# A change to a kernel

A Trainium2 kernel in Tile for eight cores. Each change is traced through the code before it is run; then its result is given, and at the end why.

## The inputs

From the reference program:

~~~python
D_MODEL = 2048
BATCH = 1
SEQ = 256
DEPTH = 2
HEAD_DIM = 128
ROPE_THETA = 10000.0
NORM_EPS = 1e-6
A_HEADS = 8
A_WIDTH = A_HEADS * HEAD_DIM
DIL_CONFIGS = ((128, 1), (512, 4), (2048, 16))
B_HEADS = 4
B_VDIM = 2 * HEAD_DIM
B_WIDTH = B_HEADS * B_VDIM
Q_BLOCK = 128
C_HEADS = D_MODEL // HEAD_DIM
C_WIDTH = C_HEADS * HEAD_DIM
MOBA_BLOCK = 256
MOBA_TOPK = 3
MOBA_Q_CHUNK = 16
AB_IN = 3 * A_WIDTH + 3 * B_WIDTH + (A_WIDTH + B_WIDTH)
C_IN = 4 * C_WIDTH
N_AB = (DEPTH + 1) // 2
N_C = DEPTH // 2
kernel_name = "hybrid_dilated_diff_moba_gated"
_drawn_inputs = setup_float32
def setup_float32(seed: int = 0) -> dict:
    key = jax.random.key(0)
    ks = jax.random.split(key, 10)
    f32 = jnp.float32
    x = jax.random.normal(ks[0], (BATCH, SEQ, D_MODEL), f32)
    norm_ab = 1.0 + 0.02 * jax.random.normal(ks[1], (N_AB, D_MODEL), f32)
    w_in_ab = jax.random.normal(ks[2], (N_AB, D_MODEL, AB_IN), f32) * D_MODEL ** -0.5
    w_out_ab = jax.random.normal(ks[3], (N_AB, A_WIDTH + B_WIDTH, D_MODEL), f32) * (A_WIDTH + B_WIDTH) ** -0.5
    lam_ab = 0.1 * jax.random.normal(ks[4], (N_AB, 4, HEAD_DIM), f32)
    subln_ab = 1.0 + 0.02 * jax.random.normal(ks[5], (N_AB, B_VDIM), f32)
    norm_c = 1.0 + 0.02 * jax.random.normal(ks[6], (N_C, D_MODEL), f32)
    w_in_c = jax.random.normal(ks[7], (N_C, D_MODEL, C_IN), f32) * D_MODEL ** -0.5
    w_out_c = jax.random.normal(ks[8], (N_C, C_WIDTH, D_MODEL), f32) * C_WIDTH ** -0.5
    final_norm = 1.0 + 0.02 * jax.random.normal(ks[9], (D_MODEL,), f32)
    return {"x": x, "norm_ab": norm_ab, "w_in_ab": w_in_ab, "w_out_ab": w_out_ab,
            "lam_ab": lam_ab, "subln_ab": subln_ab, "norm_c": norm_c, "w_in_c": w_in_c,
            "w_out_c": w_out_c, "final_norm": final_norm}
def setup_float32(seed=0):
    import zlib
    import numpy as np
    out = dict(_drawn_inputs(seed))
    spreads = {}
    factors = {'norm_ab': 4.14, 'subln_ab': 8.0, 'norm_c': 8.0, 'final_norm': 2.788}
    for name, (base, spread) in spreads.items():
        noise = np.random.default_rng([zlib.crc32(name.encode()), seed]).standard_normal(out[name].shape)
        drawn = base * np.exp(spread * noise) if base else spread * noise
        out[name] = __import__('jax').numpy.asarray(drawn.astype(out[name].dtype))
    for name, factor in factors.items():
        out[name] = (out[name] * factor).astype(out[name].dtype)
    return out
def setup_inputs():
    return {k: jnp.asarray(v).astype(jnp.bfloat16) for k, v in setup_float32(0).items()}
~~~

## The kernel

This version passes the check below.

~~~python
import math
import numpy as np
import concourse.bass as bass
from concourse import mybir
BF = mybir.dt.bfloat16
F32 = mybir.dt.float32
H = mybir.dt.float16
ALU = mybir.AluOpType
ACTF = mybir.ActivationFunctionType
AX = mybir.AxisListType
NEG = -1.0e30
def input_shard_spec():
    return {}
def _tables():
    i = np.arange(128)[:, None]
    j = np.arange(128)[None, :]
    diag_rel = i - j
    off_rel = 128 + i - j
    def mult(rel):
        n = ((rel >= 0) & (rel <= 128)).astype(np.float64)
        n += (rel >= 0) & (rel % 4 == 0)
        n += (rel >= 0) & (rel % 16 == 0)
        return n
    with np.errstate(divide="ignore"):
        a_off, a_diag = (np.where(mult(r) > 0, np.log(mult(r)), NEG) for r in (off_rel, diag_rel))
    causal = np.where(diag_rel >= 0, 0.0, NEG)
    off = np.stack([a_off, np.zeros((128, 128))])
    diag = np.stack([a_diag, causal])
    mask = np.concatenate([off, diag], 2).astype(np.float32)
    inv = 1.0 / (10000.0 ** (np.arange(0, 128, 2, dtype=np.float64) / 128))
    ang = np.arange(256, dtype=np.float64)[None, :] * inv[:, None]
    s = 128.0 ** -0.25
    com = np.concatenate([np.cos(ang) * s, np.sin(ang) * s], 1).astype(np.float32)
    sc = np.zeros((2, 128, 8), np.float32)
    sc[0, :, 0] = 1.0
    sc[1, :, 1] = -1.0
    sc[0, :, 6] = 0.5
    sc[1, :, 2] = 0.5 * (1.0 - (0.8 - 0.6 * math.exp(0.0)))
    sc[1, :, 3] = 1.0 / 256
    sc[0, :, 4] = 1.0
    sc[1, :, 4] = 1e-6
    sc[1, :, 5] = 1.0
    return mask, com, sc
def kernel(tc, ins, outs):
    nc = tc.nc
    x = ins["x"]
    out = outs[0]
    w_ab, wo_ab, w_c, wo_c = ins["w_in_ab"], ins["w_out_ab"], ins["w_in_c"], ins["w_out_c"]
    lam_init = 0.8 - 0.6 * math.exp(0.0)
    mask_np, com_np, sc_np = _tables()
    mask_t = nc.inline_tensor(mask_np, name="t_mask")
    com_t = nc.inline_tensor(com_np, name="t_com")
    sc_t = nc.inline_tensor(sc_np, name="t_sc")
    V, S, T, G = nc.vector, nc.scalar, nc.tensor, nc.gpsimd
    ET = mybir.EngineType
    with tc.sbuf_pool(name="cst", bufs=1) as cst, tc.sbuf_pool(name="wk", bufs=2) as wk, tc.psum_pool(
        name="pm", bufs=4
    ) as pm, tc.psum_pool(name="ps", bufs=3) as ps, tc.psum_pool(name="pd", bufs=1) as pd, tc.manual_schedule(
        engines={ET.PE, ET.Activation, ET.DVE, ET.Pool}
    ):
        def ptile(shape, dt=F32, big=False):
            if big:
                return pm.tile(shape, dt, name="pmt", tag="pm")
            return ps.tile(shape, dt, name="pst", tag="ps")
        v16 = cst.tile([16, 128], BF, name="v16")
        v8 = cst.tile([8, 128], BF, name="v8")
        xt = cst.tile([128, 2, 2048], BF, name="xt")
        wab = [cst.tile([128, 16, 256], BF, name=f"wab{i}") for i in range(4)]
        wcc = [cst.tile([128, 16, 256], BF, name=f"wcc{i}") for i in range(4)]
        woab = cst.tile([128, 16, 256], BF, name="woab")
        wocc = cst.tile([128, 16, 256], BF, name="wocc")
        com = cst.tile([128, 512], F32, name="com")
        mask = cst.tile([128, 512], F32, name="mask")
        sc = cst.tile([128, 8], F32, name="sc")
        xown = cst.tile([128, 2, 256], BF, name="xown")
        gfin = cst.tile([128, 256], BF, name="gfin")
        nc.sync.dma_start(out=v16[:], in_=ins["norm_ab"][0].rearrange("(k p) -> k p", p=128))
        xr = x[0].rearrange("(b p) d -> p b d", p=128)
        for q in range(4):
            (nc.sync if q else nc.scalar).dma_start(out=xt[:, :, 512 * q : 512 * q + 512], in_=xr[:, :, 512 * q : 512 * q + 512])
        pid = nc.sync.partition_id()
        cls = nc.sync.snap(pid // 4)
        c256 = nc.sync.snap(pid * 256)
        hist = []
        def wload(tile_, src, q, depth=None):
            d = nc.sync.dma_start(
                out=tile_[:, 4 * q : 4 * q + 4, :], in_=src.rearrange("(k p) n -> p k n", p=128)[:, 4 * q : 4 * q + 4, :]
            )
            if depth:
                tc.add_manual_dep(
                    d.ins,
                    hist[-depth].ins.name,
                    mybir.DependencyInfo(mybir.DependencyClass.Sync, mybir.DependencyReason.DATA),
                    reason="keep the DMA queue short",
                )
            hist.append(d)
        offs_ab = [cls * 2048 + c256, cls * 2048 + c256 + 1024, cls * 2048 + c256 + 2048, c256 + 6144]
        srcs_ab = [w_ab[0][:, bass.ds(nc.sync.snap(o), 256)] for o in offs_ab]
        srcs_c = [w_c[0][:, bass.ds(nc.sync.snap(c256 + 2048 * g), 256)] for g in range(4)]
        for q in range(4):
            wload(wab[0], srcs_ab[0], q)
            if q == 1:
                nc.sync.dma_start(out=com[0:64], in_=com_t[:, :])
        for q in range(4):
            wload(wab[1], srcs_ab[1], q)
        nc.sync.dma_start(out=sc[:], in_=sc_t[bass.ds(cls, 1)].rearrange("a p n -> (a p) n"))
        nc.sync.dma_start(out=v8[0:2, :], in_=ins["norm_c"][0][bass.ds(c256, 256)].rearrange("(k p) -> k p", p=128))
        nc.sync.dma_start(out=v8[2:4, :], in_=ins["subln_ab"][0].rearrange("(k p) -> k p", p=128))
        nc.sync.dma_start(out=v8[4:8, :], in_=ins["lam_ab"][0])
        for q in range(4):
            wload(wab[2], srcs_ab[2], q)
        nc.sync.dma_start(out=mask[:, 0:256], in_=mask_t[bass.ds(cls, 1)].rearrange("a p n -> (a p) n"))
        for q in range(4):
            wload(wab[3], srcs_ab[3], q)
        nc.sync.dma_start(out=xown[:], in_=x[0][:, bass.ds(c256, 256)].rearrange("(b p) d -> p b d", p=128))
        nc.sync.dma_start(out=gfin[:], in_=ins["final_norm"][bass.ds(c256, 256)].partition_broadcast(128))
        so_ab = wo_ab[0][:, bass.ds(c256, 256)]
        so_c = wo_c[0][:, bass.ds(c256, 256)]
        for q in range(4):
            wload(woab, so_ab, q)
        for q in range(4):
            wload(wcc[0], srcs_c[0], q)
        for g in (1, 2, 3):
            for q in range(4):
                wload(wcc[g], srcs_c[g], q, 3)
        for q in range(4):
            wload(wocc, so_c, q, 3)
        warm = cst.tile([128, 512], BF, name="warm")
        idf = cst.tile([128, 128], F32, name="idf")
        idb = cst.tile([128, 128], BF, name="idb")
        idh = cst.tile([128, 128], H, name="idh")
        onesf = cst.tile([128, 128], F32, name="onesf")
        onesb = cst.tile([128, 1], BF, name="onesb")
        mhalf = cst.tile([128, 2], F32, name="mhalf")
        V.memset(warm[:], 0.0)
        V.memset(mask[:, 256:512], 0.0)
        G.memset(onesf[:], 1.0)
        G.affine_select(idf[:], onesf[:], [[-1, 128]], ALU.is_equal, 0.0, base=0, channel_multiplier=1)
        G.affine_select(mask[:, 384:512], mask[:, 384:512], [[-1, 128]], ALU.is_ge, NEG, base=0, channel_multiplier=1)
        V.memset(onesb[:], 1.0)
        V.memset(mhalf[:], -0.5)
        V.tensor_copy(idb[:], idf[:])
        V.tensor_copy(idh[:], idf[:])
        dm = pd.tile([128, 512], F32, name="dm")
        def keep_warm(n):
            for _ in range(n):
                T.matmul(dm[:], lhsT=warm[:, 0:128], rhs=warm[:], start=True, stop=True)
        gab = cst.tile([128, 16], F32, name="gab")
        xg = cst.tile([128, 16, 256], H, name="xg")
        ssx = cst.tile([128, 2, 4], F32, name="ssx")
        def squares(q):
            for b in range(2):
                junk = wk.tile([128, 512], BF, name="junk")
                S.activation(junk[:], xt[:, b, 512 * q : 512 * q + 512], ACTF.Square, accum_out=ssx[:, b, q : q + 1])
        keep_warm(6)
        p0 = ptile([128, 16], BF)
        T.transpose(p0[:], v16[:], idb[0:16, 0:16])
        V.tensor_copy(gab[:], p0[:])
        squares(0)
        for q in range(4):
            for h in range(2):
                pt = ptile([128, 2, 256], BF)
                for k in range(2):
                    for b in range(2):
                        c0 = 512 * q + 256 * h + 128 * k
                        T.transpose(pt[:, k, 128 * b : 128 * b + 128], xt[:, b, c0 : c0 + 128], idb[:])
                for k in range(2):
                    kk = 4 * q + 2 * h + k
                    V.tensor_scalar(xg[:, kk, :], pt[:, k, :], gab[:, kk : kk + 1], None, ALU.mult)
        for q in range(1, 4):
            squares(q)
        G.tensor_copy(com[64:128], com[0:64])
        G.tensor_scalar(com[0:64, 256:512], com[0:64, 256:512], -1.0, None, ALU.mult)
        cosT, sinT = com[:, 0:256], com[:, 256:512]
        tab = [cst.tile([128, 3, 2, 128], F32, name=f"tab{i}") for i in range(2)]
        rcol = [cst.tile([128, 2], F32, name=f"rcol{i}") for i in range(2)]
        def rstd(ss, layer, bs):
            n = len(bs)
            rc = rcol[layer][:, bs[0] : bs[0] + n]
            ms = wk.tile([128, n], F32, name=f"ms{layer}")
            V.tensor_scalar(ms[:], ss, 1.0 / 2048, 1e-6, ALU.mult, ALU.add)
            G.tensor_tensor(rc, ms[:], mhalf[:, 0:n], ALU.pow)
            dg = wk.tile([128, n, 128], F32, name=f"dg{layer}")
            for i in range(n):
                V.tensor_scalar(dg[:, i, :], idf[:], rc[:, i : i + 1], None, ALU.mult)
            return dg
        def tables(dg, layer, bs):
            n = len(bs)
            pr = ptile([128, n, 128])
            T.matmul(pr[:], lhsT=onesf[:], rhs=dg[:], start=True, stop=True)
            t = tab[layer][:, :, bs[0] : bs[0] + n, :]
            prf = pr[:].rearrange("p n t -> p (n t)")
            tok = slice(128 * bs[0], 128 * (bs[0] + n))
            V.tensor_tensor(t[:, 0].rearrange("p n t -> p (n t)"), prf, cosT[:, tok], ALU.mult)
            V.tensor_tensor(t[:, 1].rearrange("p n t -> p (n t)"), prf, sinT[:, tok], ALU.mult)
            S.copy(t[:, 2].rearrange("p n t -> p (n t)"), prf)
        def rope(psq, cr, sr, dst, add):
            t1 = wk.tile([128, 2, 128], F32, name="t1")
            t2 = wk.tile([128, 2, 128], F32, name="t2")
            V.tensor_tensor(t1[:], psq, cr, ALU.mult)
            V.tensor_tensor(t2[0:64], psq[64:128], sr[0:64], ALU.mult)
            V.tensor_tensor(t2[64:128], psq[0:64], sr[64:128], ALU.mult)
            add.tensor_tensor(dst, t1[:], t2[:], ALU.add)
        def scores(b, qk):
            nj = 128 * (b + 1)
            sp = ptile([128, 2, nj])
            for s in range(2):
                for jb in range(b + 1):
                    T.matmul(sp[:, s, 128 * jb : 128 * jb + 128], lhsT=qk[b][:, s], rhs=qk[jb][:, 2 + s], start=True, stop=True)
            return sp
        def softmax(b, sp, msk, lam):
            nj = 128 * (b + 1)
            neg = wk.tile([128, 2, nj], F32, name=f"neg{b}")
            nm = wk.tile([128, 2], F32, name="nm")
            den = wk.tile([128, 2], F32, name="den")
            pp = wk.tile([128, 2, nj], H, name=f"pp{b}")
            for s in range(2):
                V.tensor_tensor_reduce(
                    neg[:, s], sp[:, s], msk[:, 128 * (1 - b) : 256], -1.0, 3.0e38, ALU.add, ALU.min, nm[:, s : s + 1]
                )
                S.activation(pp[:, s], neg[:, s], ACTF.Exp, bias=nm[:, s : s + 1], scale=-1.0, accum_out=den[:, s : s + 1])
            rd = wk.tile([128, 2], F32, name="rd")
            V.reciprocal(rd[:], den[:])
            pn = wk.tile([128, 2, nj], H, name=f"pn{b}")
            V.tensor_scalar(pn[:, 0], pp[:, 0], rd[:, 0:1], None, ALU.mult)
            if lam is not None:
                V.tensor_scalar(pn[:, 1], pp[:, 1], rd[:, 1:2], lam[:], ALU.mult, ALU.mult)
            else:
                V.tensor_scalar(pn[:, 1], pp[:, 1], rd[:, 1:2], None, ALU.mult)
            return pn
        def ptrans(b, pn, cross):
            ptp = ptile([128, 2, b + 1, 128])
            for hh in range(2):
                for jb in range(b + 1):
                    o = ptp[:, hh, jb, :]
                    js = slice(128 * jb, 128 * jb + 128)
                    T.matmul(o, lhsT=pn[:, hh, js], rhs=idh[:], start=True, stop=cross is None)
                    if cross is not None:
                        T.matmul(o, lhsT=pn[:, 1 - hh, js], rhs=cross[:], start=False, stop=True)
            pts = wk.tile([128, 2, b + 1, 128], H, name=f"pts{b}")
            S.copy(pts[:], ptp[:])
            return pts
        def pv(b, pts, vs):
            po = ptile([128, 2, 128])
            for hh in range(2):
                for jb in range(b + 1):
                    T.matmul(
                        po[:, hh, :], lhsT=vs[jb][:, 128 * hh : 128 * hh + 128], rhs=pts[:, hh, jb, :], start=jb == 0, stop=jb == b
                    )
            return po
        def proj(rhs, w, f, n, pt=None):
            pt = pt if pt is not None else ptile([128, n], big=True)[:]
            for k in range(16):
                T.matmul(pt, lhsT=w[:, k, 128 * f : 128 * f + 128], rhs=rhs(k), start=k == 0, stop=k == 15)
            return pt
        def vmm(pvt, lhs, w, ks):
            for k in ks:
                T.matmul(pvt[:], lhsT=lhs(k), rhs=w[:, k, :], start=k == 0, stop=k == 15)
        def vout(pvt, rc, tag):
            vs = cst.tile([128, 256], H, name=f"v{tag}")
            S.activation(vs[:], pvt[:], ACTF.Copy, scale=rc)
            return vs
        def gate_in(pz, rb):
            zs = wk.tile([128, 128], F32, name="zs", bufs=4)
            V.tensor_tensor(zs[:], pz, rb, ALU.mult)
            return zs
        def gate_th(zs):
            th = wk.tile([128, 128], F32, name="th", bufs=4)
            S.activation(th[:], zs[:], ACTF.Tanh, scale=0.5)
            return th
        def gate_out(zs, th, dst):
            V.scalar_tensor_tensor(dst, th[:], 1.0, zs[:], ALU.add, ALU.mult)
        yab_r = [cst.tile([128, 8, 256], H, name=f"yabr{b}") for b in range(2)]
        x1_r = [cst.tile([128, 8, 258], H, name=f"x1r{b}") for b in range(2)]
        yc0_r = cst.tile([128, 8, 256], H, name="yc0r")
        yc1_r = [cst.tile([128, 8, 128], H, name=f"yc1r{f}") for f in range(2)]
        x20_r = cst.tile([128, 8, 258], BF, name="x20r")
        x21_r = [cst.tile([128, 8, 130], BF, name=f"x21r{f}") for f in range(2)]
        bufs = (*yab_r, *x1_r, yc0_r, *yc1_r, x20_r, *x21_r)
        with tc.collective(replica_groups=[list(range(8))], shared_outs=[t[:] for t in bufs], sems=len(bufs)) as cc:
            nsem = iter(cc.sems)
            def allgather(dst, src):
                sem = next(nsem)
                inc = cc.remote_dma_broadcast_einops(dst[:], src[:], remote_sem=sem, repeat="R p f -> S p R f")
                cc.wait_inc(sem, inc, acquire=[dst[:]])
            xa = lambda k: xg[:, k, :]
            xb = [lambda k, b=b: xg[:, k, 128 * b : 128 * b + 128] for b in range(2)]
            pq = [ptile([128, 2, 128], big=True) for f in range(2)]
            def q_mm(ks):
                for k in ks:
                    for f in range(2):
                        T.matmul(
                            pq[f][:], lhsT=wab[0][:, k, 128 * f : 128 * f + 128], rhs=xg[:, k, :], start=k == 0, stop=k == 15
                        )
            q_mm(range(12))
            ssc = wk.tile([128, 2], F32, name="ssc")
            V.tensor_reduce(ssc[:], ssx[:], AX.X, ALU.add)
            dga = rstd(ssc[:], 0, [0, 1])
            q_mm(range(12, 16))
            tables(dga, 0, [0, 1])
            qka = cst.tile([128, 4, 2, 128], F32, name="qka")
            qk = [qka[:, :, b, :] for b in range(2)]
            def k_proj(b):
                pk = ptile([128, 2, 128], big=True)
                for f in range(2):
                    proj(xb[b], wab[1], f, 128, pk[:, f])
                return pk
            def k_rope(b, pk):
                cr, sr = (tab[0][:, i, b].unsqueeze(1).to_broadcast([128, 2, 128]) for i in range(2))
                rope(pk[:], cr, sr, qka[:, 2:4, b], V)
            for f in range(2):
                rope(pq[f][:], tab[0][:, 0], tab[0][:, 1], qka[:, f], G)
            pk = k_proj(0)
            k_rope(0, pk)
            pk = ptile([128, 2, 128], big=True)
            proj(xb[1], wab[1], 0, 128, pk[:, 0])
            sp0 = scores(0, qk)
            proj(xb[1], wab[1], 1, 128, pk[:, 1])
            vc = cst.tile([128, 8], F32, name="vc")
            lp = wk.tile([128, 2], F32, name="lp")
            le = wk.tile([128, 2], F32, name="le")
            lamA = cst.tile([128, 1], F32, name="lamA")
            gsub = cst.tile([128, 2], F32, name="gsub")
            beta = cst.tile([128, 1], BF, name="beta")
            dx = cst.tile([128, 128], H, name="dx")
            p1 = ptile([128, 8], BF)
            T.transpose(p1[:], v8[:], idb[0:8, 0:8])
            V.tensor_copy(vc[:], p1[:])
            G.tensor_scalar(beta[:], onesf[:, 0:1], sc[:, 3:4], None, ALU.mult)
            G.tensor_scalar(dx[:], idf[:], sc[:, 5:6], None, ALU.mult)
            V.tensor_tensor(lp[:, 0:1], vc[:, 4:5], vc[:, 5:6], ALU.mult)
            V.tensor_tensor(lp[:, 1:2], vc[:, 6:7], vc[:, 7:8], ALU.mult)
            pv0 = ptile([128, 256], big=True)
            vmm(pv0, xb[0], wab[2], range(4))
            pl = ptile([128, 2])
            T.matmul(pl[:], lhsT=onesf[:], rhs=lp[:], start=True, stop=True)
            S.activation(le[:], pl[:], ACTF.Exp)
            V.tensor_tensor(lamA[:], le[:, 0:1], le[:, 1:2], ALU.subtract)
            V.tensor_scalar(lamA[:], lamA[:], lam_init, None, ALU.add)
            V.tensor_scalar(lamA[:], lamA[:], sc[:, 1:2], sc[:, 0:1], ALU.mult, ALU.add)
            V.tensor_scalar(gsub[:], vc[:, 2:4], sc[:, 2:3], sc[:, 6:7], ALU.mult, ALU.add)
            pn0 = softmax(0, sp0, mask[:, 0:256], lamA)
            k_rope(1, pk)
            vmm(pv0, xb[0], wab[2], range(4, 16))
            va = [vout(pv0, rcol[0][:, 0:1], "a0")]
            def ab_tail(po):
                sq = wk.tile([128, 2, 128], BF, name="sq")
                S.activation(sq[:], po[:], ACTF.Square)
                return sq
            def ab_og(po, gz):
                og = wk.tile([128, 2, 128], F32, name="og")
                for hh in range(2):
                    V.scalar_tensor_tensor(og[:, hh, :], po[:, hh, :], gsub[:, hh : hh + 1], gz[:, hh, :], ALU.mult, ALU.mult)
                return og
            def ab_send(sq):
                pss = ptile([128, 1])
                for hh in range(2):
                    T.matmul(pss[:], lhsT=sq[:, hh, :], rhs=beta[:], start=hh == 0, stop=hh == 1)
                ms = wk.tile([128, 1], F32, name="msn")
                V.tensor_scalar(ms[:], pss[:], sc[:, 4:5], None, ALU.add)
                rs = wk.tile([128, 1], F32, name="rsn")
                G.tensor_tensor(rs[:], ms[:], mhalf[:, 0:1], ALU.pow)
                dg = wk.tile([128, 128], F32, name="dgn")
                V.tensor_scalar(dg[:], idf[:], rs[:], None, ALU.mult)
                return dg
            def ab_send2(b, og, dg):
                rs = ptile([128, 128])
                T.matmul(rs[:], lhsT=onesf[:], rhs=dg[:], start=True, stop=True)
                yt = wk.tile([128, 256], H, name="yt")
                V.tensor_tensor(
                    yt[:].rearrange("p (f t) -> p f t", f=2), og[:], rs[:].unsqueeze(1).to_broadcast([128, 2, 128]), ALU.mult
                )
                allgather(yab_r[b], yt)
            def gates(pz, rb):
                gz = wk.tile([128, 2, 128], F32, name="gz")
                zs = [gate_in(pz[f], rb) for f in range(2)]
                th = [gate_th(zs[f]) for f in range(2)]
                for f in range(2):
                    gate_out(zs[f], th[f], gz[:, f])
                return gz
            rb = [tab[0][:, 2, b] for b in range(2)]
            pz = [ptile([128, 128], big=True) for f in range(2)]
            def z0_mm(ks):
                for k in ks:
                    for f in range(2):
                        T.matmul(
                            pz[f][:], lhsT=wab[3][:, k, 128 * f : 128 * f + 128], rhs=xb[0](k), start=k == 0, stop=k == 15
                        )
            pts0 = ptrans(0, pn0, dx)
            z0_mm(range(6))
            po = pv(0, pts0, va)
            sq = ab_tail(po)
            z0_mm(range(6, 10))
            dgn = ab_send(sq)
            z0_mm(range(10, 16))
            gz = gates([p[:] for p in pz], rb[0])
            og = ab_og(po, gz)
            pv1 = ptile([128, 256], big=True)
            vmm(pv1, xb[1], wab[2], range(4))
            ab_send2(0, og, dgn)
            vmm(pv1, xb[1], wab[2], range(4, 16))
            va.append(vout(pv1, rcol[0][:, 1:2], "a1"))
            sp1 = scores(1, qk)
            pn1 = softmax(1, sp1, mask[:, 0:256], lamA)
            pz1 = [proj(xb[1], wab[3], 0, 128)]
            x1b = [cst.tile([128, 2, 128], H, name=f"x1b{b}") for b in range(2)]
            def outproj(b, fill):
                pay = cst.tile([128, 258], H, name=f"x1p{b}")
                sq = wk.tile([128, 2, 128], BF, name="sqx")
                pxs = []
                for f in range(2):
                    px = ptile([128, 128], big=True)
                    pxs.append(px)
                    T.matmul(px[:], lhsT=xown[:, b, 128 * f : 128 * f + 128], rhs=idb[:], start=True, stop=False)
                    for k in range(16):
                        T.matmul(
                            px[:],
                            lhsT=woab[:, k, 128 * f : 128 * f + 128],
                            rhs=yab_r[b][:, k // 2, 128 * (k % 2) : 128 * (k % 2) + 128],
                            start=False,
                            stop=k == 15,
                        )
                    S.activation(sq[:, f], px[:], ACTF.Square)
                    if f == 0:
                        V.tensor_scalar(pay[:, 0:128], px[:], vc[:, 0:1], None, ALU.mult)
                    else:
                        S.activation(pay[:, 128:256], px[:], ACTF.Copy, scale=vc[:, 1:2])
                fill()
                pss = ptile([128, 1])
                for f in range(2):
                    T.matmul(pss[:], lhsT=sq[:, f, :], rhs=onesb[:], start=f == 0, stop=f == 1)
                pb = pay[:, 256:258].bitcast(BF)
                V.tensor_copy(pb[:, 0:1], pss[:])
                V.tensor_tensor(pb[:, 1:2], pss[:], pb[:, 0:1], ALU.subtract)
                allgather(x1_r[b], pay)
                for f in range(2):
                    S.copy(x1b[b][:, f], pxs[f][:])
            def fill0():
                pz1.append(proj(xb[1], wab[3], 1, 128))
            outproj(0, fill0)
            pts = ptrans(1, pn1, dx)
            gz = gates(pz1, rb[1])
            po = pv(1, pts, va)
            sq = ab_tail(po)
            dgn = ab_send(sq)
            og = ab_og(po, gz)
            keep_warm(4)
            ab_send2(1, og, dgn)
            xc = [lambda k, b=b: x1_r[b][:, k // 2, 128 * (k % 2) : 128 * (k % 2) + 128] for b in range(2)]
            qkc = [cst.tile([128, 4, 128], H, name=f"qkc{b}") for b in range(2)]
            rbc = [tab[1][:, 2, b] for b in range(2)]
            def c_qk(b, hook=None):
                ssc = wk.tile([128, 1], F32, name="sscc")
                V.tensor_reduce(ssc[:], x1_r[b][:, :, 256:258].bitcast(BF), AX.XY, ALU.add)
                dgc = rstd(ssc[:], 1, [b])
                cr, sr = (tab[1][:, i, b].unsqueeze(1).to_broadcast([128, 2, 128]) for i in range(2))
                pk = ptile([128, 2, 128], big=True)
                proj(xc[b], wcc[1], 0, 128, pk[:, 0])
                if hook:
                    hook()
                proj(xc[b], wcc[1], 1, 128, pk[:, 1])
                tables(dgc, 1, [b])
                rope(pk[:], cr, sr, qkc[b][:, 2:4], V)
                pq = ptile([128, 2, 128], big=True)
                for f in range(2):
                    proj(xc[b], wcc[0], f, 128, pq[:, f])
                rope(pq[:], cr, sr, qkc[b][:, 0:2], V)
            def c_v(b):
                pvt = ptile([128, 256], big=True)
                vmm(pvt, xc[b], wcc[2], range(16))
                return vout(pvt, rcol[1][:, b : b + 1], f"c{b}")
            def c_y(po, f, gz, dst):
                V.scalar_tensor_tensor(dst, po, 0.5, gz[:, f], ALU.mult, ALU.mult)
            c_qk(0)
            vcl = []
            outproj(1, lambda: vcl.append(c_v(0)))
            sp = scores(0, qkc)
            pn = softmax(0, sp, mask[:, 256:512], None)
            pz = [proj(xc[0], wcc[3], f, 128) for f in range(2)]
            gz0 = gates(pz, rbc[0])
            pts = ptrans(0, pn, None)
            def c0_out():
                po = pv(0, pts, vcl)
                yt = cst.tile([128, 256], H, name="ytc0")
                for f in range(2):
                    c_y(po[:, f], f, gz0, yt[:, 128 * f : 128 * f + 128])
                allgather(yc0_r, yt)
            c_qk(1, c0_out)
            pz = [proj(xc[1], wcc[3], f, 128) for f in range(2)]
            sp = scores(1, qkc)
            pn = softmax(1, sp, mask[:, 256:512], None)
            gz1 = gates(pz, rbc[1])
            def c_vh(h):
                pvt = ptile([128, 128], big=True)
                for k in range(16):
                    T.matmul(pvt[:], lhsT=xc[1](k), rhs=wcc[2][:, k, 128 * h : 128 * h + 128], start=k == 0, stop=k == 15)
                vs = cst.tile([128, 128], H, name=f"vc1{h}")
                S.activation(vs[:], pvt[:], ACTF.Copy, scale=rcol[1][:, 1:2])
                return vs
            px0 = ptile([128, 256], big=True)
            def p4_0(ks):
                for k in ks:
                    T.matmul(
                        px0[:],
                        lhsT=yc0_r[:, k // 2, 128 * (k % 2) : 128 * (k % 2) + 128],
                        rhs=wocc[:, k, :],
                        start=k == 0,
                        stop=False,
                    )
            def pv_h(h, vs):
                po = ptile([128, 128])
                T.matmul(po[:], lhsT=vcl[0][:, 128 * h : 128 * h + 128], rhs=pts1[:, h, 0, :], start=True, stop=False)
                T.matmul(po[:], lhsT=vs[:], rhs=pts1[:, h, 1, :], start=False, stop=True)
                yt = cst.tile([128, 128], H, name=f"ytc1{h}")
                c_y(po[:], h, gz1, yt[:])
                allgather(yc1_r[h], yt)
            v0 = c_vh(0)
            p4_0(range(8))
            pts1 = ptrans(1, pn, None)
            v1 = c_vh(1)
            pv_h(0, v0)
            p4_0(range(8, 12))
            pv_h(1, v1)
            p4_0(range(12, 16))
            def x2_out(px, f0, nf, pay):
                n = 128 * nf
                junk = wk.tile([128, n], BF, name="junk2")
                s2 = wk.tile([128, 1], F32, name="s2")
                S.activation(junk[:], px[:], ACTF.Square, accum_out=s2[:])
                V.tensor_tensor(pay[:, 0:n], px[:], gfin[:, 128 * f0 : 128 * f0 + n], ALU.mult)
                V.tensor_copy(pay[:, n : n + 1], s2[:])
                V.tensor_tensor(pay[:, n + 1 : n + 2], s2[:], pay[:, n : n + 1], ALU.subtract)
            for f in range(2):
                T.matmul(px0[:, 128 * f : 128 * f + 128], lhsT=x1b[0][:, f, :], rhs=idh[:], start=False, stop=f == 1)
            pay0 = cst.tile([128, 258], BF, name="x2p0")
            x2_out(px0, 0, 2, pay0)
            allgather(x20_r, pay0)
            pxh = [ptile([128, 128], big=True) for f in range(2)]
            for f in range(2):
                T.matmul(pxh[f][:], lhsT=x1b[1][:, f, :], rhs=idh[:], start=True, stop=False)
            for f in range(2):
                for r in range(8):
                    T.matmul(
                        pxh[f][:], lhsT=yc1_r[0][:, r, :], rhs=wocc[:, 2 * r, 128 * f : 128 * f + 128], start=False, stop=False
                    )
            for f in range(2):
                for r in range(8):
                    T.matmul(
                        pxh[f][:],
                        lhsT=yc1_r[1][:, r, :],
                        rhs=wocc[:, 2 * r + 1, 128 * f : 128 * f + 128],
                        start=False,
                        stop=r == 7,
                    )
                pay = cst.tile([128, 130], BF, name=f"x2p1{f}")
                x2_out(pxh[f], f, 1, pay)
                allgather(x21_r[f], pay)
            def final(b, parts, nh):
                ms = None
                for i, p in enumerate(parts):
                    ss = wk.tile([128, 1], F32, name=f"ssf{i}")
                    V.tensor_reduce(ss[:], p[:, :, nh : nh + 2], AX.XY, ALU.add)
                    m = wk.tile([128, 1], F32, name=f"msf{i}")
                    if ms is None:
                        V.tensor_scalar(m[:], ss[:], 1.0 / 2048, 1e-6, ALU.mult, ALU.add)
                    else:
                        V.scalar_tensor_tensor(m[:], ss[:], 1.0 / 2048, ms[:], ALU.mult, ALU.add)
                    ms = m
                rc = wk.tile([128, 1], F32, name="rcf")
                G.tensor_tensor(rc[:], ms[:], mhalf[:, 0:1], ALU.pow)
                od = out[0, 128 * b : 128 * b + 128, :]
                for e, (r0, r1) in enumerate(((0, 3), (6, 8), (3, 6))):
                    ot = cst.tile([128, r1 - r0, 256], BF, name=f"ot{b}{e}")
                    for i, p in enumerate(parts):
                        o = ot[:, :, nh * i : nh * i + nh]
                        if e != 1:
                            V.tensor_scalar(o, p[:, r0:r1, 0:nh], rc[:], None, ALU.mult)
                        else:
                            S.activation(o, p[:, r0:r1, 0:nh], ACTF.Copy, scale=rc[:])
                    q = nc.sync if e != 1 else nc.scalar
                    q.dma_start(out=od[:, 256 * r0 : 256 * r1], in_=ot[:].rearrange("p r f -> p (r f)"))
            final(0, [x20_r], 256)
            final(1, x21_r, 128)
~~~

## The check

Each version is built for the chip and then run in the instruction-level simulator with its race detector on. The run must end, and the outputs must be finite and agree with the reference within bounds. A version can fail by a data race, a semaphore race, a deadlock, NaN or inf, wrong values, a read of memory that it has not written, or a refusal by the build. The simulator fills memory that was never written with NaN and refuses most reads of bytes that still belong to an earlier tile. Tile gives a tile its slot at its first write; tiles of one tag take their slots in the order in which the code first writes them, while other ready work may be reordered; a deadlock over slots is found when the kernel is built.

## Change 1, to the kernel above

~~~diff
--- before.py
+++ after.py
@@ -99,7 +99,7 @@
         srcs_c = [w_c[0][:, bass.ds(nc.sync.snap(c256 + 2048 * g), 256)] for g in range(4)]
         for q in range(4):
             wload(wab[0], srcs_ab[0], q)
-            if q == 1:
+            if q == 0:
                 nc.sync.dma_start(out=com[0:64], in_=com_t[:, :])
         for q in range(4):
             wload(wab[1], srcs_ab[1], q)
@@ -195,8 +195,9 @@
             V.tensor_tensor(t[:, 1].rearrange("p n t -> p (n t)"), prf, sinT[:, tok], ALU.mult)
             S.copy(t[:, 2].rearrange("p n t -> p (n t)"), prf)
         def rope(psq, cr, sr, dst, add):
-            t1 = wk.tile([128, 2, 128], F32, name="t1")
-            t2 = wk.tile([128, 2, 128], F32, name="t2")
+            shape = [128] + list(psq.shape[1:])
+            t1 = wk.tile(shape, F32, name=f"t1_{len(shape)}", bufs=3)
+            t2 = wk.tile(shape, F32, name=f"t2_{len(shape)}", bufs=3)
             V.tensor_tensor(t1[:], psq, cr, ALU.mult)
             V.tensor_tensor(t2[0:64], psq[64:128], sr[0:64], ALU.mult)
             V.tensor_tensor(t2[64:128], psq[0:64], sr[64:128], ALU.mult)
@@ -208,7 +209,7 @@
                 for jb in range(b + 1):
                     T.matmul(sp[:, s, 128 * jb : 128 * jb + 128], lhsT=qk[b][:, s], rhs=qk[jb][:, 2 + s], start=True, stop=True)
             return sp
-        def softmax(b, sp, msk, lam):
+        def softmax(b, sp, msk, lam, hook=None):
             nj = 128 * (b + 1)
             neg = wk.tile([128, 2, nj], F32, name=f"neg{b}")
             nm = wk.tile([128, 2], F32, name="nm")
@@ -219,6 +220,8 @@
                     neg[:, s], sp[:, s], msk[:, 128 * (1 - b) : 256], -1.0, 3.0e38, ALU.add, ALU.min, nm[:, s : s + 1]
                 )
                 S.activation(pp[:, s], neg[:, s], ACTF.Exp, bias=nm[:, s : s + 1], scale=-1.0, accum_out=den[:, s : s + 1])
+            if hook:
+                hook()
             rd = wk.tile([128, 2], F32, name="rd")
             V.reciprocal(rd[:], den[:])
             pn = wk.tile([128, 2, nj], H, name=f"pn{b}")
@@ -271,17 +274,17 @@
         def gate_out(zs, th, dst):
             V.scalar_tensor_tensor(dst, th[:], 1.0, zs[:], ALU.add, ALU.mult)
         yab_r = [cst.tile([128, 8, 256], H, name=f"yabr{b}") for b in range(2)]
-        x1_r = [cst.tile([128, 8, 258], H, name=f"x1r{b}") for b in range(2)]
+        x1_r = [cst.tile([128, 8, 129], F32, name=f"x1r{b}") for b in range(2)]
         yc0_r = cst.tile([128, 8, 256], H, name="yc0r")
         yc1_r = [cst.tile([128, 8, 128], H, name=f"yc1r{f}") for f in range(2)]
-        x20_r = cst.tile([128, 8, 258], BF, name="x20r")
-        x21_r = [cst.tile([128, 8, 130], BF, name=f"x21r{f}") for f in range(2)]
+        x20_r = cst.tile([128, 8, 129], F32, name="x20r")
+        x21_r = [cst.tile([128, 8, 65], F32, name=f"x21r{f}") for f in range(2)]
         bufs = (*yab_r, *x1_r, yc0_r, *yc1_r, x20_r, *x21_r)
         with tc.collective(replica_groups=[list(range(8))], shared_outs=[t[:] for t in bufs], sems=len(bufs)) as cc:
             nsem = iter(cc.sems)
             def allgather(dst, src):
                 sem = next(nsem)
-                inc = cc.remote_dma_broadcast_einops(dst[:], src[:], remote_sem=sem, repeat="R p f -> S p R f")
+                inc = cc.remote_dma_broadcast_einops(dst[:], src if isinstance(src, bass.AP) else src[:], remote_sem=sem, repeat="R p f -> S p R f")
                 cc.wait_inc(sem, inc, acquire=[dst[:]])
             xa = lambda k: xg[:, k, :]
             xb = [lambda k, b=b: xg[:, k, 128 * b : 128 * b + 128] for b in range(2)]
@@ -308,14 +311,15 @@
             def k_rope(b, pk):
                 cr, sr = (tab[0][:, i, b].unsqueeze(1).to_broadcast([128, 2, 128]) for i in range(2))
                 rope(pk[:], cr, sr, qka[:, 2:4, b], V)
-            for f in range(2):
-                rope(pq[f][:], tab[0][:, 0], tab[0][:, 1], qka[:, f], G)
+            def q_rope(b):
+                for f in range(2):
+                    rope(pq[f][:, b], tab[0][:, 0, b], tab[0][:, 1, b], qka[:, f, b], G)
+            q_rope(0)
             pk = k_proj(0)
             k_rope(0, pk)
+            q_rope(1)
             pk = ptile([128, 2, 128], big=True)
             proj(xb[1], wab[1], 0, 128, pk[:, 0])
-            sp0 = scores(0, qk)
-            proj(xb[1], wab[1], 1, 128, pk[:, 1])
             vc = cst.tile([128, 8], F32, name="vc")
             lp = wk.tile([128, 2], F32, name="lp")
             le = wk.tile([128, 2], F32, name="le")
@@ -330,27 +334,29 @@
             G.tensor_scalar(dx[:], idf[:], sc[:, 5:6], None, ALU.mult)
             V.tensor_tensor(lp[:, 0:1], vc[:, 4:5], vc[:, 5:6], ALU.mult)
             V.tensor_tensor(lp[:, 1:2], vc[:, 6:7], vc[:, 7:8], ALU.mult)
-            pv0 = ptile([128, 256], big=True)
-            vmm(pv0, xb[0], wab[2], range(4))
+            sp0 = scores(0, qk)
+            def consts():
+                V.tensor_tensor(lamA[:], le[:, 0:1], le[:, 1:2], ALU.subtract)
+                V.tensor_scalar(lamA[:], lamA[:], lam_init, None, ALU.add)
+                V.tensor_scalar(lamA[:], lamA[:], sc[:, 1:2], sc[:, 0:1], ALU.mult, ALU.add)
+                V.tensor_scalar(gsub[:], vc[:, 2:4], sc[:, 2:3], sc[:, 6:7], ALU.mult, ALU.add)
             pl = ptile([128, 2])
             T.matmul(pl[:], lhsT=onesf[:], rhs=lp[:], start=True, stop=True)
             S.activation(le[:], pl[:], ACTF.Exp)
-            V.tensor_tensor(lamA[:], le[:, 0:1], le[:, 1:2], ALU.subtract)
-            V.tensor_scalar(lamA[:], lamA[:], lam_init, None, ALU.add)
-            V.tensor_scalar(lamA[:], lamA[:], sc[:, 1:2], sc[:, 0:1], ALU.mult, ALU.add)
-            V.tensor_scalar(gsub[:], vc[:, 2:4], sc[:, 2:3], sc[:, 6:7], ALU.mult, ALU.add)
-            pn0 = softmax(0, sp0, mask[:, 0:256], lamA)
+            pn0 = softmax(0, sp0, mask[:, 0:256], lamA, consts)
+            proj(xb[1], wab[1], 1, 128, pk[:, 1])
             k_rope(1, pk)
-            vmm(pv0, xb[0], wab[2], range(4, 16))
+            pv0 = ptile([128, 256], big=True)
+            vmm(pv0, xb[0], wab[2], range(16))
             va = [vout(pv0, rcol[0][:, 0:1], "a0")]
             def ab_tail(po):
                 sq = wk.tile([128, 2, 128], BF, name="sq")
                 S.activation(sq[:], po[:], ACTF.Square)
                 return sq
-            def ab_og(po, gz):
+            def ab_og(po):
                 og = wk.tile([128, 2, 128], F32, name="og")
                 for hh in range(2):
-                    V.scalar_tensor_tensor(og[:, hh, :], po[:, hh, :], gsub[:, hh : hh + 1], gz[:, hh, :], ALU.mult, ALU.mult)
+                    V.tensor_scalar(og[:, hh, :], po[:, hh, :], gsub[:, hh : hh + 1], None, ALU.mult)
                 return og
             def ab_send(sq):
                 pss = ptile([128, 1])
@@ -363,17 +369,26 @@
                 dg = wk.tile([128, 128], F32, name="dgn")
                 V.tensor_scalar(dg[:], idf[:], rs[:], None, ALU.mult)
                 return dg
-            def ab_send2(b, og, dg):
+            def ab_norm(og, dg):
                 rs = ptile([128, 128])
                 T.matmul(rs[:], lhsT=onesf[:], rhs=dg[:], start=True, stop=True)
-                yt = wk.tile([128, 256], H, name="yt")
-                V.tensor_tensor(
-                    yt[:].rearrange("p (f t) -> p f t", f=2), og[:], rs[:].unsqueeze(1).to_broadcast([128, 2, 128]), ALU.mult
-                )
-                allgather(yab_r[b], yt)
-            def gates(pz, rb):
+                og2 = wk.tile([128, 2, 128], F32, name="og2")
+                V.tensor_tensor(og2[:], og[:], rs[:].unsqueeze(1).to_broadcast([128, 2, 128]), ALU.mult)
+                return og2
+            def gate_y(pz, rb, og2, dst):
+                zs = wk.tile([128, 2, 128], F32, name="zs2")
+                th = wk.tile([128, 2, 128], F32, name="th2")
+                zo = wk.tile([128, 2, 128], F32, name="zo")
+                for f in range(2):
+                    V.tensor_tensor(zs[:, f], pz[f], rb, ALU.mult)
+                    S.activation(th[:, f], zs[:, f], ACTF.Tanh, scale=0.5)
+                V.tensor_tensor(zo[:], zs[:], og2[:], ALU.mult)
+                for f in range(2):
+                    V.scalar_tensor_tensor(dst[:, f], th[:, f], 1.0, zo[:, f], ALU.add, ALU.mult)
+            def gates_in(pz, rb):
+                return [gate_in(pz[f], rb) for f in range(2)]
+            def gates_out(zs):
                 gz = wk.tile([128, 2, 128], F32, name="gz")
-                zs = [gate_in(pz[f], rb) for f in range(2)]
                 th = [gate_th(zs[f]) for f in range(2)]
                 for f in range(2):
                     gate_out(zs[f], th[f], gz[:, f])
@@ -390,22 +405,24 @@
             z0_mm(range(6))
             po = pv(0, pts0, va)
             sq = ab_tail(po)
-            z0_mm(range(6, 10))
+            z0_mm(range(6, 9))
             dgn = ab_send(sq)
-            z0_mm(range(10, 16))
-            gz = gates([p[:] for p in pz], rb[0])
-            og = ab_og(po, gz)
+            og = ab_og(po)
+            z0_mm(range(9, 16))
+            yt0 = wk.tile([128, 2, 128], H, name="yt")
+            og2 = ab_norm(og, dgn)
+            gate_y([p[:] for p in pz], rb[0], og2, yt0)
+            allgather(yab_r[0], yt0[:].rearrange("p f t -> p (f t)"))
             pv1 = ptile([128, 256], big=True)
-            vmm(pv1, xb[1], wab[2], range(4))
-            ab_send2(0, og, dgn)
-            vmm(pv1, xb[1], wab[2], range(4, 16))
+            vmm(pv1, xb[1], wab[2], range(16))
             va.append(vout(pv1, rcol[0][:, 1:2], "a1"))
             sp1 = scores(1, qk)
             pn1 = softmax(1, sp1, mask[:, 0:256], lamA)
             pz1 = [proj(xb[1], wab[3], 0, 128)]
             x1b = [cst.tile([128, 2, 128], H, name=f"x1b{b}") for b in range(2)]
             def outproj(b, fill):
-                pay = cst.tile([128, 258], H, name=f"x1p{b}")
+                pay = cst.tile([128, 129], F32, name=f"x1p{b}")
+                payh = pay[:, 0:128].bitcast(H)
                 sq = wk.tile([128, 2, 128], BF, name="sqx")
                 pxs = []
                 for f in range(2):
@@ -422,36 +439,41 @@
                         )
                     S.activation(sq[:, f], px[:], ACTF.Square)
                     if f == 0:
-                        V.tensor_scalar(pay[:, 0:128], px[:], vc[:, 0:1], None, ALU.mult)
+                        V.tensor_scalar(payh[:, 0:128], px[:], vc[:, 0:1], None, ALU.mult)
                     else:
-                        S.activation(pay[:, 128:256], px[:], ACTF.Copy, scale=vc[:, 1:2])
-                fill()
+                        S.activation(payh[:, 128:256], px[:], ACTF.Copy, scale=vc[:, 1:2])
+                fill(0)
                 pss = ptile([128, 1])
                 for f in range(2):
                     T.matmul(pss[:], lhsT=sq[:, f, :], rhs=onesb[:], start=f == 0, stop=f == 1)
-                pb = pay[:, 256:258].bitcast(BF)
-                V.tensor_copy(pb[:, 0:1], pss[:])
-                V.tensor_tensor(pb[:, 1:2], pss[:], pb[:, 0:1], ALU.subtract)
+                V.tensor_copy(pay[:, 128:129], pss[:])
                 allgather(x1_r[b], pay)
+                fill(1)
                 for f in range(2):
                     S.copy(x1b[b][:, f], pxs[f][:])
-            def fill0():
-                pz1.append(proj(xb[1], wab[3], 1, 128))
+            def fill0(i):
+                if i == 0:
+                    pz1.append(ptile([128, 128], big=True)[:])
+                for k in range(6) if i == 0 else range(6, 16):
+                    T.matmul(pz1[1], lhsT=wab[3][:, k, 128:256], rhs=xb[1](k), start=k == 0, stop=k == 15)
             outproj(0, fill0)
             pts = ptrans(1, pn1, dx)
-            gz = gates(pz1, rb[1])
             po = pv(1, pts, va)
             sq = ab_tail(po)
             dgn = ab_send(sq)
-            og = ab_og(po, gz)
-            keep_warm(4)
-            ab_send2(1, og, dgn)
-            xc = [lambda k, b=b: x1_r[b][:, k // 2, 128 * (k % 2) : 128 * (k % 2) + 128] for b in range(2)]
+            og = ab_og(po)
+            keep_warm(5)
+            def ab1_out():
+                og2 = ab_norm(og, dgn)
+                yt = wk.tile([128, 2, 128], H, name="yt")
+                gate_y(pz1, rb[1], og2, yt)
+                allgather(yab_r[1], yt[:].rearrange("p f t -> p (f t)"))
+            xc = [lambda k, b=b: x1_r[b][:, k // 2, 64 * (k % 2) : 64 * (k % 2) + 64].bitcast(H) for b in range(2)]
             qkc = [cst.tile([128, 4, 128], H, name=f"qkc{b}") for b in range(2)]
             rbc = [tab[1][:, 2, b] for b in range(2)]
             def c_qk(b, hook=None):
                 ssc = wk.tile([128, 1], F32, name="sscc")
-                V.tensor_reduce(ssc[:], x1_r[b][:, :, 256:258].bitcast(BF), AX.XY, ALU.add)
+                V.tensor_reduce(ssc[:], x1_r[b][:, :, 128:129], AX.XY, ALU.add)
                 dgc = rstd(ssc[:], 1, [b])
                 cr, sr = (tab[1][:, i, b].unsqueeze(1).to_broadcast([128, 2, 128]) for i in range(2))
                 pk = ptile([128, 2, 128], big=True)
@@ -471,14 +493,19 @@
                 return vout(pvt, rcol[1][:, b : b + 1], f"c{b}")
             def c_y(po, f, gz, dst):
                 V.scalar_tensor_tensor(dst, po, 0.5, gz[:, f], ALU.mult, ALU.mult)
-            c_qk(0)
+            c_qk(0, ab1_out)
             vcl = []
-            outproj(1, lambda: vcl.append(c_v(0)))
+            pvc0 = ptile([128, 256], big=True)
+            def fill1(i):
+                vmm(pvc0, xc[0], wcc[2], range(4) if i == 0 else range(4, 16))
+            outproj(1, fill1)
             sp = scores(0, qkc)
+            vcl.append(vout(pvc0, rcol[1][:, 0:1], "c0"))
             pn = softmax(0, sp, mask[:, 256:512], None)
             pz = [proj(xc[0], wcc[3], f, 128) for f in range(2)]
-            gz0 = gates(pz, rbc[0])
+            zs = gates_in(pz, rbc[0])
             pts = ptrans(0, pn, None)
+            gz0 = gates_out(zs)
             def c0_out():
                 po = pv(0, pts, vcl)
                 yt = cst.tile([128, 256], H, name="ytc0")
@@ -488,8 +515,10 @@
             c_qk(1, c0_out)
             pz = [proj(xc[1], wcc[3], f, 128) for f in range(2)]
             sp = scores(1, qkc)
-            pn = softmax(1, sp, mask[:, 256:512], None)
-            gz1 = gates(pz, rbc[1])
+            hold = {}
+            def zs1():
+                hold["zs"] = gates_in(pz, rbc[1])
+            pn = softmax(1, sp, mask[:, 256:512], None, zs1)
             def c_vh(h):
                 pvt = ptile([128, 128], big=True)
                 for k in range(16):
@@ -517,6 +546,7 @@
             v0 = c_vh(0)
             p4_0(range(8))
             pts1 = ptrans(1, pn, None)
+            gz1 = gates_out(hold["zs"])
             v1 = c_vh(1)
             pv_h(0, v0)
             p4_0(range(8, 12))
@@ -525,14 +555,12 @@
             def x2_out(px, f0, nf, pay):
                 n = 128 * nf
                 junk = wk.tile([128, n], BF, name="junk2")
-                s2 = wk.tile([128, 1], F32, name="s2")
-                S.activation(junk[:], px[:], ACTF.Square, accum_out=s2[:])
-                V.tensor_tensor(pay[:, 0:n], px[:], gfin[:, 128 * f0 : 128 * f0 + n], ALU.mult)
-                V.tensor_copy(pay[:, n : n + 1], s2[:])
-                V.tensor_tensor(pay[:, n + 1 : n + 2], s2[:], pay[:, n : n + 1], ALU.subtract)
+                S.activation(junk[:], px[:], ACTF.Square, accum_out=pay[:, 64 * nf : 64 * nf + 1])
+                pb = pay[:, 0 : 64 * nf].bitcast(BF)
+                V.tensor_tensor(pb, px[:], gfin[:, 128 * f0 : 128 * f0 + n], ALU.mult)
             for f in range(2):
                 T.matmul(px0[:, 128 * f : 128 * f + 128], lhsT=x1b[0][:, f, :], rhs=idh[:], start=False, stop=f == 1)
-            pay0 = cst.tile([128, 258], BF, name="x2p0")
+            pay0 = cst.tile([128, 129], F32, name="x2p0")
             x2_out(px0, 0, 2, pay0)
             allgather(x20_r, pay0)
             pxh = [ptile([128, 128], big=True) for f in range(2)]
@@ -552,14 +580,14 @@
                         start=False,
                         stop=r == 7,
                     )
-                pay = cst.tile([128, 130], BF, name=f"x2p1{f}")
+                pay = cst.tile([128, 65], F32, name=f"x2p1{f}")
                 x2_out(pxh[f], f, 1, pay)
                 allgather(x21_r[f], pay)
             def final(b, parts, nh):
                 ms = None
                 for i, p in enumerate(parts):
                     ss = wk.tile([128, 1], F32, name=f"ssf{i}")
-                    V.tensor_reduce(ss[:], p[:, :, nh : nh + 2], AX.XY, ALU.add)
+                    V.tensor_reduce(ss[:], p[:, :, nh // 2 : nh // 2 + 1], AX.XY, ALU.add)
                     m = wk.tile([128, 1], F32, name=f"msf{i}")
                     if ms is None:
                         V.tensor_scalar(m[:], ss[:], 1.0 / 2048, 1e-6, ALU.mult, ALU.add)
@@ -569,14 +597,15 @@
                 rc = wk.tile([128, 1], F32, name="rcf")
                 G.tensor_tensor(rc[:], ms[:], mhalf[:, 0:1], ALU.pow)
                 od = out[0, 128 * b : 128 * b + 128, :]
-                for e, (r0, r1) in enumerate(((0, 3), (6, 8), (3, 6))):
+                for e, (r0, r1) in enumerate(((0, 3), (3, 8)) if b == 0 else ((0, 2), (5, 8), (2, 5))):
                     ot = cst.tile([128, r1 - r0, 256], BF, name=f"ot{b}{e}")
                     for i, p in enumerate(parts):
                         o = ot[:, :, nh * i : nh * i + nh]
+                        src = p[:, r0:r1, 0 : nh // 2].bitcast(BF)
                         if e != 1:
-                            V.tensor_scalar(o, p[:, r0:r1, 0:nh], rc[:], None, ALU.mult)
+                            V.tensor_scalar(o, src, rc[:], None, ALU.mult)
                         else:
-                            S.activation(o, p[:, r0:r1, 0:nh], ACTF.Copy, scale=rc[:])
+                            S.activation(o, src, ACTF.Copy, scale=rc[:])
                     q = nc.sync if e != 1 else nc.scalar
                     q.dma_start(out=od[:, 256 * r0 : 256 * r1], in_=ot[:].rearrange("p r f -> p (r f)"))
             final(0, [x20_r], 256)
~~~

### Trace

1. Hunks in order.
   - The `com` load moves one weight quarter earlier.
   - `rope` takes its shape from `psq`, with tags `t1_2`, `t1_3`, `t2_2`, `t2_3` at 3 bufs.
   - `softmax` gains a hook.
   - `x1_r`, `x20_r`, `x21_r` become F32 of 129, 129 and 65 words. `allgather` accepts an AP.
   - Q rope is split by token block. `scores(0)`, `consts` and `pv0` move.
   - `gates` splits into `gate_y` (tags `zs2`, `th2`, `zo`, plus `og2` from `ab_norm`) and `gates_in`/`gates_out`.
   - `outproj` packs F32 and calls `fill` twice. The send of `yab_r[1]` moves into a hook of `c_qk(0)`.
   - `pvc0` replaces `c_v(0)`. Gate halves move in layer C.
   - `x2_out` and `final` use the packed layout, and the output pieces change.

2. `com`: the move only reorders loads on the sync queue. `hist` gets no entry from it, so `hist[-3]` still names the same loads. Nothing changes for readers.

3. Rope. `rope(pq[f][:, b], tab[0][:, 0, b], ...)` has psq [128,128], giving `t1_2` [128,128]; K calls give `t1_3` [128,2,128]. The destination `qka[:, f, b]` is [128,128]. Trips (b,f) = (0,0), (0,1), (1,0), (1,1) cover all Q. The final add is on G with SBUF operands only. `scores(0)` reads `qka` slots 0..3 of block 0, written by `q_rope(0)` and `k_rope(0)`. `scores(1)` comes after `q_rope(1)` and `k_rope(1)`.

4. Does `lamA` have a value when softmax reads it? The hook `consts` runs before `rd` and writes `lamA` and `gsub`. `le` comes from `S.activation(le[:], pl[:], ACTF.Exp)`, issued before softmax; `vc` is copied earlier. The read `lam[:]` follows the hook, so it sees a written tile.

5. PSUM tag `pm`, 4 slots, first writes in order: pq0, pq1, pk0, pk1. Fifth, `pv0` needs a Q slot, freed by `q_rope(1)`, already earlier on V. `pz` takes the next two; their owners end at `q_rope(1)` and `k_rope(0)`. `pv1` takes pk1's slot, ended by `k_rope(1)`. Then pz1[0], px0, px1 and pz1[1] fill all four.
   - Now pz1 is held until `ab1_out`. Can pk of `c_qk(0)` get a slot before that hook? `S.copy(x1b[b][:, f], pxs[f][:])` ends px0 and px1 before the call, so pk and later pq fit. The copies wait on finished matmuls.
   - `outproj(1)` takes px0 and px1 from the pz1 slots, ended by `gate_y`, and `pvc0` takes pk's slot, ended by rope. Although `pvc0` is created before `outproj(1)`, its first write is in `fill(0)`, after both px.
   - The two layer-C pz take pq's and a px slot. In `c_qk(1)` pk takes the other px slot, and pq takes one ended by `vout(pvc0)` or `gates_in`. The later pz pair is read in the `zs1` hook, before `v1` needs a slot. No cycle forms.

6. Tag `ps`, 3 slots: p1, sp0, pl, ptp, po, pss, rs. `p1` ends at the `vc` copy, `pl` at the Exp, `sp0` in softmax. `ab_og(po)` now precedes `ab_norm`, so po ends early. In `c_qk(0)` the order is rs, then pr, with po, pss and ptp already consumed by instructions issued before. This tag progresses too.

7. Does the late send of `yab_r[1]` make cores wait on each other? Each core sends yab0, x1_0, yab1, x1_1 in the same code order, each with its own `next(nsem)`. PE waits in `proj(xc[0], ...)` for x1_0, which every core has already sent. `outproj(1)` reads `yab_r[1]` after `c_qk(0, ab1_out)`. Ten buffers match ten sends.

8. Gate algebra: the old value was po·gsub·(th+1)·zs·rs. Now `og`=po·gsub, `og2`=og·rs, `zo`=zs·og2, `dst`=(th+1)·zo. These are equal up to rounding, in F32 until the fp16 output. V instructions take at most one PSUM tensor (`po`, `pz[f]` or `rs`). `yt0` is fully written for f=0 and 1 before the send.

9. Accumulations. `fill0` runs k=0..5 then 6..15, start at 0, stop at 15. `fill1` runs 0..3 then 4..15. The pss matmuls between them use another tile, so another bank; the PSUM page of the Trainium skill makes `first_mm` clear only its own bank and quadrants. For pk1, half f=0 is complete when f=1 starts, so the cleared bits cost nothing because data stay.

10. Packed payloads. `payh` is 256 fp16 over words 0..127, and word 128 holds pss in F32. `xc`: k=0 words 0..63 of rank 0, k=1 words 64..127, k=15 words 64..127 of rank 7. `x1_r[b][:, :, 128:129]` sums eight F32 values. `x2_out`: nf=2 uses word 128, nf=1 word 64; `final` reads `nh // 2` = 128 or 64. Every word is written before its send. Do F32 views of fp16 pairs make NaN? A finite fp16 or bf16 upper half never has an all-ones F32 exponent.

11. Output pieces: block 0 covers 0–3 and 3–8; block 1 covers 0–2, 5–8 and 2–5. All eight ranks are written once, with separate `ot` names.

12. Layer-C gates: `gates_in` fills `zs` (4 bufs), and `gates_out` reads the held list. `gz0` is ready before `c0_out`, and `gz1` before `pv_h(0, v0)`. `hold["zs"]` is set by the softmax hook.

13. Space. Growth is 5,120 B in rope plus 8,192 B in `og2`, `zs2`, `th2`, `zo`. Summing per partition, padded to 32 B: ten weights 81,920; `xt` and `xg` 16,384; receivers 32,928; other `cst` tiles 36,128; `cst` 167,360. `wk` at its bufs comes to 52,224. The total is 219,584 B.
    - The active size is 229,376 B, so it fits there. With the 16 KiB descriptor scratch removed, about 208 KiB remain and the total is about 6,700 B over; the earlier code stood near 206,336 B.
    - The SBUF page of the Trainium skill describes that scratch as the SWDGE ring carveout. The printed kernel issues `dma_start` only from `nc.sync` and `nc.scalar`. Whether this build still reserves the scratch is not in the printed lines. This stays open as the main risk.

14. Weighing. Dependencies, slots, semaphores, indices and values all close. The riskiest new access is the delayed pz1 read in `ab1_out`, closed by `S.copy(x1b[b][:, f], pxs[f][:])` freeing two slots. The remaining danger is a refusal for space, possible only if the unused ring is reserved. The forecast is a pass, with a build refusal as the alternative.

Verdict before the run: it passes the check (chance of passing: 60 in 100).

### Result

The version was refused by the build.

~~~text
ValueError: Not enough space for pool "wk" with 51 kb per partition, max_allocated=0 in MemoryType.SB. There was 44.40625 kb per partition left
Pool allocated at kernel.py:68
~~~

## Trying a fix

Step 13 found it: the scratch is reserved. `wk` asks for 51 kb, exactly its 52,224 B, against 44.40625 kb, 45,472 B, left after `cst`. A repair must free 6,752 B; tiles whose earlier use ends before their next write need only one buffer.

~~~diff
--- before.py
+++ after.py
@@ -181,5 +181,5 @@
             V.tensor_scalar(ms[:], ss, 1.0 / 2048, 1e-6, ALU.mult, ALU.add)
             G.tensor_tensor(rc, ms[:], mhalf[:, 0:n], ALU.pow)
-            dg = wk.tile([128, n, 128], F32, name=f"dg{layer}")
+            dg = wk.tile([128, n, 128], F32, name=f"dg{layer}", bufs=1)
             for i in range(n):
                 V.tensor_scalar(dg[:, i, :], idf[:], rc[:, i : i + 1], None, ALU.mult)
@@ -212,5 +212,5 @@
         def softmax(b, sp, msk, lam, hook=None):
             nj = 128 * (b + 1)
-            neg = wk.tile([128, 2, nj], F32, name=f"neg{b}")
+            neg = wk.tile([128, 2, nj], F32, name=f"neg{b}", bufs=1)
             nm = wk.tile([128, 2], F32, name="nm")
             den = wk.tile([128, 2], F32, name="den")
@@ -373,11 +373,11 @@
                 rs = ptile([128, 128])
                 T.matmul(rs[:], lhsT=onesf[:], rhs=dg[:], start=True, stop=True)
-                og2 = wk.tile([128, 2, 128], F32, name="og2")
+                og2 = wk.tile([128, 2, 128], F32, name="og2", bufs=1)
                 V.tensor_tensor(og2[:], og[:], rs[:].unsqueeze(1).to_broadcast([128, 2, 128]), ALU.mult)
                 return og2
             def gate_y(pz, rb, og2, dst):
-                zs = wk.tile([128, 2, 128], F32, name="zs2")
-                th = wk.tile([128, 2, 128], F32, name="th2")
-                zo = wk.tile([128, 2, 128], F32, name="zo")
+                zs = wk.tile([128, 2, 128], F32, name="zs2", bufs=1)
+                th = wk.tile([128, 2, 128], F32, name="th2", bufs=1)
+                zo = wk.tile([128, 2, 128], F32, name="zo", bufs=1)
                 for f in range(2):
                     V.tensor_tensor(zs[:, f], pz[f], rb, ALU.mult)
~~~

One buffer saves 4,096 B over `og2`, `zs2`, `th2` and `zo`, 3,072 B over `neg0` and `neg1`, and 1,536 B over `dg0` and `dg1`. `wk` falls to 43,520 B, leaving 1,952 B. Each tag's last read precedes its next write in program order, so no slot cycle forms. The remaining risk is a fault in the new views or payloads, which the build refusal kept from running. Chance of passing: 85 in 100.

The patched version passed the check.

The run confirms that the build takes `wk` at 43,520 B and that the check passes; the patched version was not run on a chip. The patch cures the fault, since fewer bytes are requested. It gives up a second buffer, and the overlap it allows, for `neg0`, `neg1`, `dg1`, `og2` and the `gate_y` tiles; `dg0` is made only once, so its second buffer was never used. Without the `dg` line 7,168 B are still freed, so that line is reserve, not proven needed.

## Why change 1 failed

The deciding rule is that a pool must fit in what the partition has left after the descriptor scratch: the SBUF page of the Trainium skill puts the usable part at about 208 KiB, 212,992 B. `cst` plus the remainder that the build reported is 212,832 B, 160 B short of that; what takes those 160 B is not shown.

Before the change `wk` was 38,976 B beside the same `cst`, which left room of more than 6,000 B.

On a chip. The build refuses this version, so no program exists and nothing reaches a chip.

The trace in hindsight. Step 13 found the overflow but did not believe it. Its sums for `cst` and `wk` are right, and it computed about 6,700 B over the reduced limit. It then wrote "Whether this build still reserves the scratch is not in the printed lines", and step 14 forecast a pass.

The assumption was that with `dma_start` issued only from `nc.sync` and `nc.scalar` the scratch might be given back. The page named above subtracts it from the active size without any such condition. Taking 212,992 B as the limit, the step's own total of 219,584 B already meant a refusal.

A smaller slip: the growth was listed as 5,120 + 8,192 B, leaving out the removed `s2` (64 B), though the earlier total of 206,336 B is correct.

Step 5 also says "`pv0` needs a Q slot", yet `k_rope(0)` stands before `q_rope(1)` and frees the first K slot too; which one is taken is not printed. The patched version passed, so the slots, sends and payload views of the change held in the check.

To carry over. When a change adds work tiles or raises `bufs` in a kernel already near full, add up every tag times its buffers and compare with about 208 KiB per partition, not 224 KiB, even if all printed plain DMAs are issued from `nc.sync` and `nc.scalar`.
